# A change to a kernel

A Trainium2 kernel in Tile. Each change is traced through the code before it is run; then its result is given, and at the end why.

## The inputs

From the reference program:

~~~python
D_MODEL = 1024
BATCH = 1
SEQ = 1024
DEPTH = 2
DEC_BATCH = 8
DEC_SEQ = 8
PAST_LEN = 8192
PAGE_SIZE = 128
N_MIXERS = 2
N_CONV_LAYERS = (DEPTH + 1) // 2
N_GDN_LAYERS = DEPTH // 2
D_CONV = D_MODEL
CONV_A_WIDTH = 3
GDN_HEADS = 8
GDN_DK = 128
GDN_DV = 128
GDN_QK = GDN_HEADS * GDN_DK
GDN_VW = GDN_HEADS * GDN_DV
GDN_CONV_CH = 2 * GDN_QK + GDN_VW
GDN_CONV_WIDTH = 4
GDN_IN = GDN_CONV_CH + GDN_VW + 2 * GDN_HEADS
GDN_CHUNK = 64
ALPHA = (2 * DEPTH) ** 0.25
BETA_INIT = (8 * DEPTH) ** -0.25
LN_EPS = 1e-5
NORM_EPS = 1e-6
kernel_name = 'hybrid_shortconv_gdn_adaln_deepnorm_step'
_drawn_inputs = setup_inputs
def setup_inputs(seed: int = 0) -> dict:
    key = jax.random.key(seed)
    ks = jax.random.split(key, 24)
    nrm = lambda k, s, sc: jax.random.normal(k, s, jnp.float32) * sc
    dt = jnp.exp(jax.random.uniform(ks[18], (N_GDN_LAYERS, GDN_HEADS), jnp.float32, np.log(1e-3), np.log(1e-1)))
    return {
        'x_prompt': nrm(ks[0], (BATCH, SEQ, D_MODEL), 1.0),
        'x_sample': nrm(ks[1], (DEC_BATCH, DEC_SEQ, D_MODEL), 1.0),
        'state_conv_a': nrm(ks[2], (N_CONV_LAYERS, DEC_BATCH, CONV_A_WIDTH - 1, D_CONV), 0.5),
        'state_conv_b': nrm(ks[3], (N_GDN_LAYERS, DEC_BATCH, GDN_CONV_WIDTH - 1, GDN_CONV_CH), 1.0),
        'state_ssm_b': nrm(ks[4], (N_GDN_LAYERS, DEC_BATCH, GDN_HEADS, GDN_DK, GDN_DV), 0.1),
        'c_prompt': nrm(ks[5], (BATCH, D_MODEL), 1.0),
        'c_sample': nrm(ks[6], (DEC_BATCH, D_MODEL), 1.0),
        'w_mod': nrm(ks[7], (DEPTH, D_MODEL, 3 * D_MODEL), 0.5 * D_MODEL ** -0.5),
        'b_mod': nrm(ks[8], (DEPTH, 3 * D_MODEL), 0.01),
        'ln_g': 1.0 + nrm(ks[9], (DEPTH, D_MODEL), 0.02),
        'ln_b': nrm(ks[10], (DEPTH, D_MODEL), 0.02),
        'wa_in': nrm(ks[11], (N_CONV_LAYERS, D_MODEL, 4 * D_CONV), D_MODEL ** -0.5),
        'wa_conv': nrm(ks[12], (N_CONV_LAYERS, CONV_A_WIDTH, D_CONV), CONV_A_WIDTH ** -0.5),
        'wa_out': nrm(ks[13], (N_CONV_LAYERS, D_CONV, D_MODEL), BETA_INIT * D_CONV ** -0.5),
        'wb_in': nrm(ks[14], (N_GDN_LAYERS, D_MODEL, GDN_IN), D_MODEL ** -0.5),
        'wb_conv': nrm(ks[15], (N_GDN_LAYERS, GDN_CONV_WIDTH, GDN_CONV_CH), GDN_CONV_WIDTH ** -0.5),
        'wb_a_log': jnp.log(jax.random.uniform(ks[16], (N_GDN_LAYERS, GDN_HEADS), jnp.float32, 1.0, 16.0)),
        'wb_dt_bias': dt + jnp.log(-jnp.expm1(-dt)),
        'wb_norm': 1.0 + nrm(ks[17], (N_GDN_LAYERS, GDN_DV), 0.02),
        'wb_out': nrm(ks[19], (N_GDN_LAYERS, GDN_VW, D_MODEL), BETA_INIT * GDN_VW ** -0.5),
    }
def setup_inputs(seed=0):
    import zlib
    import numpy as np
    out = dict(_drawn_inputs(seed))
    spreads = {}
    factors = {'state_conv_a': 3.93, 'b_mod': 2.715, 'wb_norm': 8.0}
    for name, (base, spread) in spreads.items():
        noise = np.random.default_rng([zlib.crc32(name.encode()), seed]).standard_normal(out[name].shape)
        drawn = base * np.exp(spread * noise) if base else spread * noise
        out[name] = __import__('jax').numpy.asarray(drawn.astype(out[name].dtype))
    for name, factor in factors.items():
        out[name] = (out[name] * factor).astype(out[name].dtype)
    return out
~~~

## The kernel

This version passes the check below. Parts that the changes do not touch are left out, as marked.

~~~python
from contextlib import ExitStack
import concourse.bass as bass
import concourse.tile as tile
from concourse import mybir
from concourse._compat import with_exitstack
F32 = mybir.dt.float32
F32R = mybir.dt.float32r
F16 = mybir.dt.float16
BF16 = mybir.dt.bfloat16
I32 = mybir.dt.int32
AF = mybir.ActivationFunctionType
ALU = mybir.AluOpType
PSUM = bass.MemoryType.PSUM
DRAM = bass.MemoryType.DRAM
P = 128
D = 1024
KT = 8
SEQ = 1024
NB = 8
TS = 8
NS = NB * TS
NT = SEQ + NS
H = 8
ALPHA = 4.0 ** 0.25
LN_EPS = 1e-5
NORM_EPS = 1e-6
GROUPS = ((0, 384), (384, 384), (768, 320))
NEG = -1e30
SC = 1024.0
MARK = None
NPRE = 5
FINE = 2
LAT = 1.2
LATS = 2.0
QKV = 4.0
PHASE = 12.0
DOUBLE = ("qg", "vt", "kt", "att")
LEVELS = (2, 4, 8, 16, 32, 64)
CONSTS = {
    "cons": (("ident", P), ("lev", 64 * len(LEVELS)), ("bsel", NB)),
    "cong": (("tri", P), ("btri", P), ("bones", P), ("ones", P), ("lmask", P), ("lmasks", P), ("m1", P), ("strict", P)),
    "conm": (("sel", 16), ("selp", P), ("sels", NS)),
}
def const_width(group):
    return sum(w for _, w in CONSTS[group])
def const_view(t, name):
    for group in CONSTS.values():
        off = 0
        for n, w in group:
            if n == name:
                return t[:, off:off + w]
            off += w
    raise KeyError(name)
class Clocked:
    def __init__(self, engine):
        self.engine, self.now = engine, 0.0
    def count(self, out, rhs):
        n = 1
        for w in out.shape[1:]:
            n *= w
        self.now += n * (2 if rhs.dtype == F32 else 1) / 2400.0 + 0.002
    def matmul(self, out, lhsT, rhs, **kw):
        self.count(out, rhs)
        self.engine.matmul(out, lhsT=lhsT, rhs=rhs, **kw)
    def transpose(self, out, in_, identity):
        self.count(out, in_)
        self.engine.transpose(out=out, in_=in_, identity=identity)
def bc(ap, axis, shape):
    return ap.unsqueeze(axis).broadcast_to(shape)
@with_exitstack
def tile_trunk(ctx, tc, I, O):
    nc = tc.nc
    V, A, G, T, SY = nc.vector, nc.scalar, nc.gpsimd, Clocked(nc.tensor), nc.sync
    cst = ctx.enter_context(tc.tile_pool(name="cst", bufs=1))
    wpool = ctx.enter_context(tc.tile_pool(name="wpool", bufs=2))
    dram = ctx.enter_context(tc.tile_pool(name="dram", bufs=1, space=DRAM))
    uctx = ctx.enter_context(ExitStack())
    upool = uctx.enter_context(tc.tile_pool(name="upool", bufs=1))
    cons = cst.tile([P, const_width("cons")], F32, name="cons")
# ... lines 80 to 82 left out
    id16 = cst.tile([P, P], F16, name="id16")
    idsc = cst.tile([P, P], F16, name="idsc")
    m1 = cst.tile([P, P], F16, name="m1")
    strict = cst.tile([P, P], F16, name="strict")
    d_y = [dram.tile([KT, P, NT], F32, name=f"d_y{l}") for l in range(2)]
    d_x1 = dram.tile([NT, D], F32, name="d_x1")
    d_gate = dram.tile([2, P, D], F32, name="d_gate")
    d_rows = dram.tile([2, 68, P], F32, name="d_rows")
    d_L = dram.tile([17, P, 4 * P], F32, name="d_L")
    d_o = dram.tile([KT, P, NT], F32, name="d_o")
    sh = [cst.tile([P, KT, 9], F32, name=f"sh{l}") for l in range(2)]
    sc = [cst.tile([P, KT, 9], F32, name=f"sc{l}") for l in range(2)]
    bm = cst.tile([P, 2, 24], F32, name="bm")
    lng = cst.tile([P, KT], F32, name="lng")
    lnb = cst.tile([P, KT], F32, name="lnb")
    wac = cst.tile([P, KT, 3], F32, name="wac")
    wbc = cst.tile([P, 24, 4], F32, name="wbc")
    nrm = cst.tile([P, 1], F32, name="nrm")
    uh = [upool.tile([P, KT, w], F32R, name=f"uh{g}") for g, (_, w) in enumerate(GROUPS)]
    ul = [upool.tile([P, KT, w], F32R, name=f"ul{g}") for g, (_, w) in enumerate(GROUPS)]
    def split(hi, lo, src):
        A.activation(hi, src, AF.Copy)
        V.tensor_tensor(lo, src, hi.bitcast(F32), ALU.subtract)
    def load_w(src, m=P):
        wr = wpool.tile([P, KT, P], F32, name="wr", bufs=1)
        wh = wpool.tile([P, KT, P], F32R, name="wh")
        wl = wpool.tile([P, KT, P], F32R, name="wl")
        SY.dma_start(wr[:, :, :m], src)
        split(wh[:, :, :m], wl[:, :, :m], wr[:, :, :m])
        return wh, wl
    def mm_k(ps, wh, wl, g, k, m=P):
        w = GROUPS[g][1]
        s, e = k == 0, k == KT - 1
        T.matmul(ps[:m, :w], lhsT=wh[:, k, :m], rhs=uh[g][:, k, :], start=s, stop=False)
        T.matmul(ps[:m, :w], lhsT=wh[:, k, :m], rhs=ul[g][:, k, :], start=False, stop=False)
        T.matmul(ps[:m, :w], lhsT=wl[:, k, :m], rhs=uh[g][:, k, :], start=False, stop=e)
    def unit(pool, wh, wl, g, m=P):
        ps = pool.tile([P, 512], F32, name="g")
        for k in range(KT):
            mm_k(ps, wh, wl, g, k, m)
        return ps
    def unit_parts(ps, wh, wl, g):
        for k in range(KT):
            mm_k(ps, wh, wl, g, k)
            if k % FINE == FINE - 1 and k < KT - 1:
                yield
    def rsqrt(pool, x, n, tag, rows=P):
        y = pool.tile([P, n], F32, name=tag + "y")[:rows]
        t = pool.tile([P, n], F32, name=tag + "t")[:rows]
        V.tensor_scalar(t.bitcast(I32), x.bitcast(I32), 1, None, ALU.logical_shift_right)
        V.tensor_scalar(y.bitcast(I32), t.bitcast(I32), -1, 0x5f3759df, ALU.mult, ALU.add)
        for _ in range(3):
            V.tensor_tensor(t, y, x, ALU.mult)
            V.scalar_tensor_tensor(t, t, -0.5, y, ALU.mult, ALU.mult)
            V.scalar_tensor_tensor(y, t, 1.5, y, ALU.add, ALU.mult)
        return y
    def load_wo(l, k, pool):
        wr = wpool.tile([P, KT, P], F32, name="wr", bufs=1).rearrange("p a b -> p (a b)")
        woh = pool.tile([P, D], F32R, name="woh%d" % k)
        wol = pool.tile([P, D], F32R, name="wol%d" % k)
        SY.dma_start(wr, I["wo"][l, k])
        split(woh, wol, wr)
        return woh, wol
    def out_proj(l, wk, po, wo, gP, gS, finish, nb, ln_in=None):
        ys, pss, xts = {}, {}, {}
        def rows(t):
            return (P if t < KT else NS), t * P
        def load_x(t):
            n, o = rows(t)
            xt = xts[t] = wk.tile([P, D], F32, name="xt", bufs=3 if l else 2)
            src = (I["x_p"][o:o + n] if t < KT else I["x_s"]) if l == 0 else d_x1[o:o + n]
            SY.dma_start(xt[:n], src)
            if l == 1:
                G.tensor_tensor(xt[:n], xt[:n], ln_in[0][:n], ALU.mult)
                G.tensor_tensor(xt[:n], xt[:n], ln_in[1][:n], ALU.add)
        def load_y(t, hf):
            n, o = rows(t)
            yr = wk.tile([P, 4, P], F32, name="yr", bufs=3)
            yh = wk.tile([P, 4, P], F32R, name="yh", bufs=nb)
            yl = wk.tile([P, 4, P], F32R, name="yl", bufs=nb)
            SY.dma_start(yr[:, :, :n], d_y[l][4 * hf:4 * hf + 4, :, o:o + n].rearrange("k p t -> p k t"))
            split(yh[:, :, :n], yl[:, :, :n], yr[:, :, :n])
            ys[t, hf] = yh, yl
        def mm(t, hf, nhs=(0, 1)):
            n, o = rows(t)
            if t not in pss:
                pss[t] = po.tile([P, 2, 512], F32, name="po")
            yh, yl = ys[t, hf]
            for q in range(4):
                k = 4 * hf + q
                for lhs, w, a, b in ((yh, 0, True, False), (yh, 1, False, False), (yl, 0, False, True)):
                    for nh in nhs:
                        T.matmul(pss[t][:n, nh], lhsT=lhs[:, q, :n], rhs=wo[k][w][:, 512 * nh:512 * nh + 512],
                                 start=(k == 0 and a), stop=(k == KT - 1 and b))
        def norm(t):
# ... lines 178 to 180 left out
            st = wk.tile([P, 2, 6], F32, name="st", bufs=2)
            mv = wk.tile([P, 2], F32, name="mv", bufs=2)
            ve = wk.tile([P, 1], F32, name="ve", bufs=2)
            nm = wk.tile([P, 1], F32, name="nm", bufs=2)
            for nh in range(2):
                c = slice(512 * nh, 512 * nh + 512)
                tmp = wk.tile([P, 512], F32, name="tmp", bufs=2)
# ... lines 188 to 222 left out
    with ExitStack() as actx:
        ast = actx.enter_context(tc.tile_pool(name="ast", bufs=1))
        gateP = ast.tile([P, D], F32, name="gateP")
        gateS = ast.tile([P, D], F32, name="gateS")
        sA = ExitStack()
        aw = sA.enter_context(tc.tile_pool(name="aw", bufs=2))
        pa = sA.enter_context(tc.tile_pool(name="pa", bufs=6, space=PSUM))
        st_a = aw.tile([P, KT, NB, 2], F32, name="st_a", bufs=1)
        cap = aw.tile([P, KT, 2], F32, name="cap", bufs=1)
        cas = aw.tile([P, KT, NB, 2], F32, name="cas", bufs=1)
        sM = ExitStack()
        mp = sM.enter_context(tc.tile_pool(name="mod", bufs=2, side="right"))
        pm = sM.enter_context(tc.tile_pool(name="pm", bufs=1, space=PSUM))
        cT = mp.tile([P, KT, 9], F32, name="cT", bufs=1)
        csT = mp.tile([P, KT, 32], F32, name="csT", bufs=1)
# ... lines 238 to 241 left out
        conm = mp.tile([P, const_width("conm")], F32, name="conm", bufs=1)
# ... lines 243 to 246 left out
        def mod_part(l, j):
            ps = pm.tile([P, 512], F32, name="mps")
            for half in range(2):
                wm = mp.tile([P, 4, 512], F32, name="wm", bufs=3)
                SY.dma_start(wm, I["wm"][l, j, :, 4 * half:4 * half + 4, :])
                for q in range(4):
                    T.matmul(ps[32 * q:32 * q + 32, :], lhsT=csT[:, 4 * half + q, :], rhs=wm[:, q, :],
                             start=(half == 0), stop=(half == 1), skip_group_check=True)
            part = mp.tile([P, 512], F32, name="part")
            A.activation(part, ps, AF.Copy)
            return part
        def mod_cols(l, j):
            part = mod_part(l, j)
            ps = pm.tile([P, 4, 16], F32, name="mp2")
            for q in range(4):
                T.matmul(ps[:, q, 0:9], lhsT=part[:, q * P:(q + 1) * P], rhs=const_view(conm, "sel")[:, 0:9], start=True, stop=True)
            for q, dst in ((0, sh[l]), (2, sc[l])):
                b0 = (0 if q == 0 else KT) + 2 * j
                V.tensor_tensor(dst[:, 2 * j:2 * j + 2, :], ps[:, q:q + 2, 0:9],
                                bc(bm[:, l, b0:b0 + 2], 2, [P, 2, 9]), ALU.add)
            V.tensor_scalar(sc[l][:, 2 * j:2 * j + 2, :], sc[l][:, 2 * j:2 * j + 2, :], 1.0, None, ALU.add)
        def mod_gate(l, j, gp, gs):
            part = mod_part(l, 4 + j)
            bg = mp.tile([P, 512], F32, name="bg", bufs=1)
            SY.dma_start(bg, I["b_mod"][l, 2 * D + 512 * j:2 * D + 512 * (j + 1)].partition_broadcast(P))
            c = slice(512 * j, 512 * j + 512)
            ps = pm.tile([P, 512], F32, name="mp2")
            T.matmul(ps, lhsT=const_view(conm, "selp"), rhs=part, start=True, stop=True)
            V.tensor_tensor(gp[:, c], ps, bg, ALU.add)
            ps = pm.tile([P, 512], F32, name="mp2")
            T.matmul(ps[:NS], lhsT=const_view(conm, "sels"), rhs=part, start=True, stop=True)
            V.tensor_tensor(gs[:NS, c], ps[:NS], bg[:NS], ALU.add)
        W0 = []
        first = [[pa.tile([P, 512], F32, name="g") for _ in range(3)] for _ in range(2)]
        for j in range(4):
# ... lines 282 to 284 left out
            for k in (2 * j, 2 * j + 1):
                xr = mp.tile([P, NT], F32, name="xr")
                uf = mp.tile([P, NT], F32, name="uf")
# ... lines 288 to 301 left out
        def chan_a(j, pre=None):
            get = {}
            def gemm(kind, i, g):
                if pre is not None and i < 2:
                    return pre[i][g]
                if i not in get:
                    get[i] = load_w(I["wa"][4 * j + i])
                return unit(pa, get[i][0], get[i][1], g)
            sz = aw.tile([P, NT], F32, name="sz")
            cs = aw.tile([P, NT], F32, name="cs")
            xb = aw.tile([P, 1106], F32, name="xb")
            acc = aw.tile([P, 1104], F32, name="acc", bufs=1)
# ... lines 314 to 350 left out
        g1P = mp.tile([P, NT], F32, name="xr")[:, :D]
        g1S = mp.tile([P, NT], F32, name="uf")[:, :D]
# ... lines 353 to 357 left out
        wop = actx.enter_context(tc.tile_pool(name="wop", bufs=1, side="right"))
# ... lines 359 to 368 left out
        wk = sO.enter_context(tc.tile_pool(name="wkA", bufs=1))
        po = sO.enter_context(tc.tile_pool(name="poA", bufs=3, space=PSUM))
        ptr = sO.enter_context(tc.tile_pool(name="ptr", bufs=2, space=PSUM))
        gp = wk.tile([P, KT, 9], F32, name="gp", bufs=1)
        bp = wk.tile([P, KT, 9], F32, name="bp", bufs=1)
# ... lines 374 to 376 left out
        def finish_a(t, n, o, xh):
            SY.dma_start(d_x1[o:o + n], xh[:n])
            g, off = (t // 3, (t % 3) * P) if t < KT else (2, 2 * P)
            for hf in range(2):
                tp = ptr.tile([P, 512], F32, name="g")
                uf = wk.tile([P, 4, P], F32, name="uf", bufs=2)
# ... lines 383 to 398 left out
    with ExitStack() as bctx:
        gc = bctx.enter_context(tc.tile_pool(name="gc", bufs=1))
        pgb = bctx.enter_context(tc.tile_pool(name="pgb", bufs=2, space=PSUM))
        pt = bctx.enter_context(tc.tile_pool(name="pt", bufs=2, space=PSUM))
        psc = bctx.enter_context(tc.tile_pool(name="psc", bufs=1, space=PSUM))
        st_b = gc.tile([P, 24, NB, 3], F32, name="st_b")
        cbp = gc.tile([P, 24, 3], F32, name="cbp")
        cbs = gc.tile([P, 24, NB, 3], F32, name="cbs")
        SY.dma_start(st_b, I["st_b"])
        beta = gc.tile([P, 68], F32, name="beta")
        neg = gc.tile([P, 68], F32, name="neg")
        ktf = gc.tile([P, 68], F32, name="ktf")
        Gc = gc.tile([P, 2, 68], F32, name="Gc")
        egl = gc.tile([P, 68], F32, name="egl")
        bsc = gc.tile([P, 68], F32, name="bsc")
        bis = gc.tile([P, 68], F32, name="bis")
        sB = ExitStack()
        bw = sB.enter_context(tc.tile_pool(name="bw", bufs=1))
        sB2 = ExitStack()
        bw2 = sB2.enter_context(tc.tile_pool(name="bw2", bufs=1))
        gt = tc.tile_pool(name="gt", bufs=1)
        gtp = gt.__enter__()
        def gates():
            cong = gtp.tile([P, const_width("cong")], F32, name="cong")
# ... lines 423 to 425 left out
            def tmp(name, w=68):
                return gtp.tile([P, w], F32, name=name)
            ba = bw.tile([P, 1152], F32, name="xb", bufs=2)[:16]
            adt = gtp.tile([P, 2, 8], F32, name="adt")
# ... lines 430 to 436 left out
            ps = pt.tile([P, 9, 16], F32, name="t0")
            for c in range(9):
                T.transpose(out=ps[:, c, :], in_=ba[:, c * P:(c + 1) * P], identity=ident[:16, :16])
            X = gtp.tile([P, 2, 68], F32, name="X")
            AD = gtp.tile([P, 2, 68], F32, name="AD")
# ... lines 442 to 466 left out
            ps = pt.tile([P, 2, 68], F32, name="t1")
# ... lines 468 to 475 left out
            pr = pt.tile([P, 2, P], F32, name="t0")
            T.transpose(out=pr[:68, 0], in_=Gc[:, 0], identity=ident)
            T.transpose(out=pr[:68, 1], in_=eg, identity=ident)
            rows = gtp.tile([68, 2, P], F32, name="rows")
# ... lines 480 to 489 left out
            for q in range(17):
                rb = gtp.tile([P, 4, P], F32, name="rb", bufs=2)
                SY.dma_start(rb, d_rows[0, 4 * q:4 * q + 4, :].partition_broadcast(P))
                for u in range(4):
                    V.scalar_tensor_tensor(rb[:, u], rb[:, u], Gc[:, 0, 4 * q + u:4 * q + u + 1],
                                           const_view(cong, "lmask" if q < 16 else "lmasks"), ALU.subtract, ALU.min)
                A.activation(rb, rb, AF.Exp)
                SY.dma_start(d_L[q], rb.rearrange("p u t -> p (u t)"))
                yield 2
        def silu_s(dst, acc):
            av = acc[:, 1024:1112].rearrange("p (b t) -> p b t", t=11)
            A.activation(dst.rearrange("p (b t) -> p b t", t=TS), av[:, :, 3:11], AF.Silu)
        heads = {}
        def qkv(h, w):
            p, hp = h // 2, h % 2
            hs = slice(64 * hp, 64 * hp + 64)
            if w == 0:
                if hp == 0:
                    heads[-1 - p] = (bw2.tile([P, 1, 2, P], F32, name="kqs", bufs=2), bw2.tile([P, P], F32, name="vss", bufs=2))
                heads[h] = ([bw.tile([P, 4, 2, P], F32, name="kq%d" % hf, bufs=2) for hf in range(2)], [])
            kq, vT = heads[h]
            kqs, vss = heads[-1 - p]
            if w == 2:
                vT += [bw2.tile([P, 512], F32, name="vT%d" % hf) for hf in range(2)]
            ci = 8 * w + h
            wh, wl = load_w(I["wb"][3 * h + w])
            xb = bw.tile([P, 1152], F32, name="xb", bufs=2)[:, :1115]
            acc = bw.tile([P, 1112], F32, name="acc")
# ... lines 518 to 520 left out
            for g, (o, n) in enumerate(GROUPS):
                ps = pgb.tile([P, 512], F32, name="g")
# ... lines 523 to 536 left out
            for hf in range(2):
                a = acc[:, 512 * hf:512 * hf + 512]
                if w == 2:
                    A.activation(vT[hf], a, AF.Silu)
                else:
                    A.activation(kq[hf][:, :, 1 - w], a.rearrange("p (c t) -> p c t", t=P), AF.Silu)
            silu_s(vss[:, hs] if w == 2 else kqs[:, 0, 1 - w, hs], acc)
            if w == 2:
                done(("gemm", h), QKV)
            if h == H - 1 and w == 2:
                SY.dma_start(O["cb_p"], cbp)
                SY.dma_start(O["cb_s"], cbs)
        def gate_z(h):
            wh, wl = load_w(I["wb"][24 + h])
            sz = bw.tile([P, 1152], F32, name="xb", bufs=2)
            ot = bw.tile([P, 1112], F32, name="acc")[:, :NT]
            SY.dma_start(ot, d_o[h])
            for g, (o, n) in enumerate(GROUPS):
                ps = pgb.tile([P, 512], F32, name="g")
                yield from unit_parts(ps, wh, wl, g)
                A.activation(sz[:, o:o + n], ps[:, :n], AF.Silu)
                yield
            G.tensor_tensor(ot, ot, sz[:, :NT], ALU.mult)
            SY.dma_start(d_y[1][h], ot)
        def transp(src_list, tg, dst=None):
            ps = pt.tile([P, 4, P], F32, name=tg)
            for c, s in enumerate(src_list):
                T.transpose(out=ps[:, c], in_=s, identity=ident)
            return ps
        def sumsq(ps, nu, tag, x):
            sq = bw.tile([P, 4], F32, name=tag)
            for c in range(nu):
                junk = bw.tile([P, P], BF16, name="junk%d" % x)
                A.activation(junk, ps[:, c], AF.Square, accum_out=sq[:, c:c + 1])
            return sq
        def part(t, s, i):
            return t.rearrange("p c (n two s) -> p (c n) two s", two=2, s=s)[:, :, i]
        def prep(r, nu, kq, vT, col, Lsrc, eGsrc, levels, x, pool):
            tg = "t%d" % (x % 2)
            three = ((0, 0), (1, 0), (0, 1))
            def new(name, shape=(P, nu, P), dt=F32):
                own = name in ("Lt", "tmp", "AH", "DH", "EH", "Y", "YH", "W")
                nb = 2 if name in DOUBLE and x == 1 else 1
                return (bw2 if own and pool is bw else pool).tile(list(shape), dt, name="%s%d" % (name, x), bufs=nb)
# ... lines 581 to 589 left out
            r["qg"] = qg
            ps = transp([kq[:, c, 0] for c in range(nu)], tg)
            sk = sumsq(ps, nu, "sk%d" % x, x)
            V.tensor_scalar(sk[:, :nu], sk[:, :nu], NORM_EPS, None, ALU.add)
            rk = rsqrt(bw, sk[:, :nu], nu, "rk%d" % x)
            kn = new("tmp")
            V.tensor_tensor(kn, ps[:, :nu], bc(rk, 2, [P, nu, P]), ALU.mult)
            yield 0.2
            G.tensor_tensor(qg, kq[:, :, 1], qg, ALU.mult)
            ps = transp(vT, tg)
            vt = new("vt")
            A.activation(vt, ps[:, :nu], AF.Copy)
            r["vt"] = vt
            if nu > 1:
                done(("vt",) + r["id"])
            kt = new("kt")
            G.tensor_tensor(kt, kn, bc(ktf[:, col:col + nu], 2, [P, nu, P]), ALU.mult)
            r["kt"] = kt
            yield 4.0
            ps = transp([kn[:, c] for c in range(nu)], tg)
            A.activation(kq[:, :, 0], ps[:, :nu], AF.Copy)
            yield 0.9
            AT = new("tmp")
            att = new("att")
            r["att"] = att
            for c0 in range(0, nu, 2):
                m = min(2, nu - c0)
                ps = pt.tile([P, 2, 2, P], F32, name=tg)
                for c in range(c0, c0 + m):
                    T.matmul(ps[:, c - c0].rearrange("p a t -> p (a t)"), lhsT=kq[:, c, 0],
                             rhs=kq[:, c].rearrange("p a t -> p (a t)"), start=True, stop=True)
                    V.scalar_tensor_tensor(AT[:, c], ps[:, c - c0, 0], bsc[:, col + c:col + c + 1], Lt[:, c], ALU.mult, ALU.mult)
                V.tensor_tensor(att[:, c0:c0 + m], ps[:, :m, 1], Lt[:, c0:c0 + m], ALU.mult)
            AH = new("AH", (P, 2, nu, P), F16)
            DH = new("DH", (P, 2, nu, P), F16)
            EH = new("EH", (P, 2, nu, P), F16)
            f = "p a c t -> p (a c) t"
            A.activation(AH[:, 0], AT, AF.Copy)
            G.tensor_copy(DH[:, 0], bc(idsc, 1, [P, nu, P]))
            G.memset(DH[:, 1], 0.0)
            V.tensor_tensor(AH[:, 1], AT, AH[:, 0], ALU.subtract)
            V.tensor_tensor(EH.rearrange(f), AH.rearrange(f), bc(m1, 1, [P, 2 * nu, P]), ALU.mult)
            V.tensor_tensor(EH[:, 0], EH[:, 0], bc(idsc, 1, [P, nu, P]), ALU.add)
            G.tensor_tensor(AH.rearrange(f), AH.rearrange(f), bc(strict, 1, [P, 2 * nu, P]), ALU.mult)
            ps = transp([kq[:, c, 1] for c in range(nu)], tg)
            r["sq"] = sumsq(ps, nu, "sq%d" % x, x)
            yield 3.5
            def flip(src, dst, s, i):
                pe = pt.tile([P, 2, 4, 64], F32, name=tg)
                rhs = part(id16.unsqueeze(1), s, i)
                for a in range(2):
                    for c in range(nu):
                        T.matmul(pe[:, a, c].rearrange("p (n s) -> p n s", s=s), lhsT=src[:, a, c], rhs=rhs, start=True, stop=True)
                for a in range(2):
                    A.activation(part(dst[:, a], s, i), pe[:, a, :nu].rearrange("p c (n s) -> p (c n) s", s=s), AF.Copy)
            flip(EH, DH, 1, 0)
            yield 1.0
            for s in levels:
                lv = lev[:, 64 * LEVELS.index(s):64 * LEVELS.index(s) + 64]
                ps = pt.tile([P, 4, 64], F32, name=tg)
# ... lines 650 to 654 left out
                Y = new("Y", (P, nu, 64))
                YH = new("YH", (P, 2, nu, 64), F16)
                V.tensor_tensor(Y, ps[:, :nu], bc(lv, 1, [P, nu, 64]), ALU.mult)
                if s > 2:
                    flip(DH, EH, s // 2, 1)
                A.activation(YH[:, 0], Y, AF.Copy)
                V.tensor_tensor(YH[:, 1], Y, YH[:, 0], ALU.subtract)
                yield 1.4
                ps = pt.tile([P, 4, 64], F32, name=tg)
                if s < 64:
                    for c in range(nu):
                        for a, b in three:
                            T.matmul(ps[:, c], lhsT=EH[:, a, c], rhs=YH[:, b, c], start=a + b == 0, stop=b == 1)
                    w = ps[:, :nu].rearrange("p c (n s) -> p (c n) s", s=s)
                    A.activation(part(DH[:, 0], s, 0), w, AF.Copy, scale=1.0 / SC)
                    V.scalar_tensor_tensor(part(DH[:, 1], s, 0), w, 1.0 / SC, part(DH[:, 0], s, 0), ALU.mult, ALU.subtract)
                    yield 1.0
            if nu > 1 and r["id"][0]:
                yield from until(("scan", r["id"][0] - 1, x))
            E = new("E")
            if s < 64:
                flip(DH, EH, s, 1)
            G.tensor_tensor(E, EH[:, 0], EH[:, 1], ALU.add)
            if s == 64:
                for c in range(nu):
                    for a, b in three:
                        T.matmul(ps[:64, c], lhsT=YH[:, b, c], rhs=EH[:, a, c, 64:], start=a + b == 0, stop=b == 1)
                A.activation(E[:64, :, 64:], ps[:64, :nu], AF.Copy, scale=1.0 / SC)
            r["E"] = E
            yield 1.0
        def norm_out(r, ops, store):
            nu, x = r["nu"], r["x"]
            so = sumsq(ops, nu, "so%d" % x, x)
            V.tensor_scalar(so[:, :nu], so[:, :nu], 1.0 / P, NORM_EPS * NORM_EPS * P, ALU.mult, ALU.add)
            V.scalar_tensor_tensor(so[:, :nu], r["sq"][:, :nu], NORM_EPS * P, so[:, :nu], ALU.mult, ALU.add)
            f = rsqrt(bw, so[:, :nu], nu, "f%d" % x)
            os_ = r["qg"]
            V.tensor_tensor(os_, ops[:, :nu], bc(f, 2, [P, nu, P]), ALU.mult)
            if nu > 1:
                done(("read",) + r["id"])
            yield 3.5
            ps = transp([os_[:, c] for c in range(nu)], r["tg"])
            oT = r["kt"] if nu > 1 else r["qg"]
            A.activation(oT, ps[:, :nu], AF.Copy, scale=nrm)
            store(oT)
        def scan(h, hf, r):
            ops = psc.tile([P, 4, P], F32, name="o")
            col = r["col"]
            S = heads.get(("S", h))
            for c in range(4):
                ps = psc.tile([P, 4, P], F32, name="s")
                if S is None:
                    R = r["vt"][:, c]
                else:
                    T.matmul(ps[:, 0], lhsT=r["kq"][:, c, 0], rhs=S, start=True, stop=True)
                    R = bw.tile([P, P], F32, name="R", bufs=2)
                    V.scalar_tensor_tensor(R, ps[:, 0], neg[:, col + c:col + c + 1], r["vt"][:, c], ALU.mult, ALU.add)
                    yield 0.55
                T.matmul(ps[:, 1], lhsT=r["E"][:, c], rhs=R, start=True, stop=True)
                vn = bw.tile([P, P], F32, name="vn", bufs=2)
                V.tensor_scalar(vn, ps[:, 1], bis[:, col + c:col + c + 1], None, ALU.mult)
                yield 0.55
                T.matmul(ps[:, 2], lhsT=r["kt"][:, c], rhs=vn, start=True, stop=True)
                Sn = bw.tile([P, P], F32, name="S", bufs=2)
                if S is None:
                    V.tensor_copy(Sn, ps[:, 2])
                else:
                    V.scalar_tensor_tensor(Sn, S, egl[:, col + c:col + c + 1], ps[:, 2], ALU.mult, ALU.add)
                    T.matmul(ops[:, c], lhsT=r["qg"][:, c], rhs=S, start=True, stop=False)
                T.matmul(ops[:, c], lhsT=r["att"][:, c], rhs=vn, start=S is None, stop=True)
                S = Sn
                yield 0.55
            heads["S", h] = S
            if hf == 1:
                SY.dma_start(O["s_p"][h], S)
            done(("scan", h, hf))
            yield 0.0
            yield from norm_out(r, ops, lambda oT: SY.dma_start(d_o[h, :, 512 * hf:512 * hf + 512], oT.rearrange("p u t -> p (u t)")))
            done(("norm", h, hf))
        def sample(p):
            kqs, vss = heads[-1 - p]
            r = {}
            def load_s0(hp):
                s0 = pools[0].tile([P, NB, P], F32, name="S0")
                SY.dma_start(s0, I["s0"][:, 2 * p + hp].rearrange("b k v -> k b v"))
                return s0
            yield from prep(r, 1, kqs, [vss], 64 + p, d_L[16, :, p * P:(p + 1) * P], d_rows[1, 64 + p:65 + p, :], (2, 4), 2, pools[0])
            col, tg = r["col"], r["tg"]
            x = pools[0].tile([P, 4, P], F32, name="vx")[:, :2].rearrange("p a (h t) -> p a h t", h=2)
            G.tensor_copy(x[:, 0].rearrange("p h t -> p (h t)"), kqs[:, 0, 0])
            G.tensor_copy(x[:, 1].rearrange("p h t -> p (h t)"), r["qg"][:, 0])
            ks = pools[0].tile([P, 4, P], F32, name="vx")[:, :2].rearrange("p a (h t) -> p a h t", h=2)
            for hp in range(2):
                s0 = load_s0(hp)
                yield 3
                kS = pt.tile([P, 2, NS], F32, name=tg)
                for b in range(NB):
                    ts = slice(b * TS, b * TS + TS)
                    T.matmul(kS[:, :, ts], lhsT=s0[:, b], rhs=x[:, :, hp, ts], start=True, stop=True)
                A.activation(ks[:, :, hp], kS, AF.Copy)
            yield 1
            ks = ks.rearrange("p a h t -> p a (h t)")
            tp = pt.tile([P, P], F32, name=tg)
            T.transpose(out=tp, in_=ks[:, 0], identity=ident)
            R = pools[0].tile([P, P], F32, name="Rs")
            V.scalar_tensor_tensor(R, tp, neg[:, col:col + 1], r["vt"][:, 0], ALU.mult, ALU.add)
            yield 1
            tp = pt.tile([P, P], F32, name=tg)
            T.matmul(tp, lhsT=r["E"][:, 0], rhs=R, start=True, stop=True)
            vn = pools[0].tile([P, P], F32, name="Rs")
            V.tensor_scalar(vn, tp, bis[:, col:col + 1], None, ALU.mult)
            yield 1
            tp = pt.tile([P, P], F32, name=tg)
            T.matmul(tp, lhsT=ks[:, 1], rhs=ident, start=True, stop=False)
            T.matmul(tp, lhsT=r["att"][:, 0], rhs=vn, start=False, stop=True)
            ops = r["new"]("os")
            A.activation(ops[:, 0], tp, AF.Copy)
            def store(oT):
                for hp in range(2):
                    SY.dma_start(d_o[2 * p + hp, :, SEQ:NT], oT[:, 0, 64 * hp:64 * hp + 64])
            yield from norm_out(r, ops, store)
            done(("sample", p))
            for hp in range(2):
                s0 = load_s0(hp)
                yield 4
                G.tensor_tensor(s0, s0, bc(r["gl"][:, NB * hp:NB * hp + NB], 2, [P, NB, P]), ALU.mult)
                rr = slice(64 * hp, 64 * hp + 64)
                for bb in range(2):
                    vx = pools[0].tile([P, 4, P], F32, name="vx")
                    V.tensor_tensor(vx[rr], bc(vn[rr], 1, [64, 4, P]), bc(bsel[rr, 4 * bb:4 * bb + 4], 2, [64, 4, P]), ALU.mult)
                    ps = pt.tile([P, 4, P], F32, name=tg)
                    T.matmul(ps.rearrange("p b v -> p (b v)"), lhsT=r["kt"][rr, 0],
                             rhs=vx[rr].rearrange("p b v -> p (b v)"), start=True, stop=True)
                    V.tensor_tensor(s0[:, 4 * bb:4 * bb + 4], s0[:, 4 * bb:4 * bb + 4], ps, ALU.add)
                    yield 3
                SY.dma_start(O["s_s"][:, 2 * p + hp].rearrange("b k v -> k b v"), s0)
            done(("sampled", p))
        chains, waiting, fillers = [], [], [[], []]
        finished = set()
        def start(gen, lat=0.0, scale=1.0):
            chains.append([T.now + lat, len(finished), gen, scale])
        def when(keys, make, lat=0.0, scale=1.0):
            waiting.append((set(keys), make, lat, scale))
        def done(key, lat=0.0):
            finished.add(key)
            for w in list(waiting):
                if w[0] <= finished:
                    waiting.remove(w)
                    start(w[1](), w[2] + lat, w[3])
        def until(*keys):
            while not set(keys) <= finished:
                yield 0.3
        def prep_half(h, hf):
            kq, vT = heads[h]
            r = heads[h, hf] = {"id": (h, hf)}
            u0 = 8 * h + 4 * hf
            yield from prep(r, 4, kq[hf], [vT[hf][:, c * P:(c + 1) * P] for c in range(4)], u0,
                            d_L[2 * h + hf], d_rows[1, u0:u0 + 4, :], LEVELS, hf, bw)
            done(("prep", h, hf))
        def early_wo():
            sB2.close()
            wop = octx.enter_context(tc.tile_pool(name="wopB", bufs=1, side="right"))
            for k in range(NPRE):
                wo.append(load_wo(1, k, wop))
                yield 2.0
        def all_gates():
            yield from gates()
            gt.__exit__(None, None, None)
            pools.append(sB2.enter_context(tc.tile_pool(name="sp", bufs=1)))
            done("gates")
# ... lines 825 to 828 left out
        for h in range(H):
            for w in range(3):
# ... lines 831 to 837 left out
                fillers[0].append((set(need), qkv, (h, w)))
            fillers[1].append(({("norm", h, 0), ("norm", h, 1), ("sample", h // 2)}, gate_z, (h,)))
            for hf in range(2):
                need = [("gemm", h)]
                if h:
                    need.append(("prep", h - 1, hf))
                if h > hf:
                    need.append(("norm", h - 1 - hf, hf))
                when(need, lambda h=h, hf=hf: prep_half(h, hf), PHASE * hf, LAT)
                need = [("prep", h, hf)]
                if hf or h:
                    last = (h, 0) if hf else (h - 1, 1)
                    need += [("scan",) + last, ("read",) + last]
                when(need, lambda h=h, hf=hf: scan(h, hf, heads[h, hf]), 0.0, LAT)
            if h % 2:
                need = [("gemm", h), "gates", ("prep", h, 0)]
                if h > 1:
                    need.append(("sampled", h // 2 - 1))
                when(need, lambda h=h: sample(h // 2), 0.0, LATS)
        when([("prep", H - 1, 0), ("prep", H - 1, 1), ("sampled", H // 2 - 1)], early_wo)
        filler = None
        while chains or filler or fillers[0] or fillers[1]:
            chains.sort(key=lambda v: (v[0], v[1]))
            if not filler:
                for q in fillers:
                    if q and q[0][0] <= finished:
                        _, make, args = q.pop(0)
                        filler = make(*args)
                        break
            if chains and (chains[0][0] <= T.now or not filler):
                cur = chains[0]
                T.now = max(T.now, cur[0])
                if MARK:
                    MARK(cur[2], nc)
                try:
                    lat = next(cur[2])
                    cur[0] = T.now + lat * cur[3]
                except StopIteration:
                    chains.remove(cur)
            else:
                assert filler, (finished, waiting, fillers)
                if MARK:
                    MARK(filler, nc)
# ... lines 881 to 886 left out
    with ExitStack() as fctx:
        wk = fctx.enter_context(tc.tile_pool(name="wkB", bufs=1))
        po = fctx.enter_context(tc.tile_pool(name="poB", bufs=4, space=PSUM))
        for k in range(NPRE, KT):
            wo.append(load_wo(1, k, wk))
        gP = wk.tile([P, D], F32, name="gP")
        gS = wk.tile([P, D], F32, name="gS")
# ... lines 894 to 896 left out
        for n in ("ln_g", "ln_b"):
            for l in range(2):
                t = wk.tile([P, D], F32, name="%s%d" % (n, l))
                SY.dma_start(t, I[n][l].partition_broadcast(P))
                lnv.append(t)
        def finish_b(t, n, o, xh):
            G.tensor_tensor(xh[:n], xh[:n], lnv[1][:n], ALU.mult)
            V.tensor_tensor(xh[:n], xh[:n], lnv[3][:n], ALU.add)
            SY.dma_start(O["y_p"][o:o + n] if t < KT else O["y_s"], xh[:n])
        out_proj(1, wk, po, wo, gP, gS, finish_b, 6, (lnv[0], lnv[2]))
_OUT = (("y_p", (SEQ, D)), ("y_s", (NS, D)), ("ca_p", (P, KT, 2)), ("cb_p", (P, 24, 3)), ("s_p", (H, P, P)),
# ... lines 908 to 936 left out
def kernel(**inputs):
# ... lines 938 to 941 left out
    def cols(w, order=None):
        n = w.shape[-1] // P
        t = w.reshape(KT, P, n, P)
        if order is not None:
            t = t[:, :, order]
        return np.ascontiguousarray(t.transpose(2, 1, 0, 3))
# ... lines 948 to 981 left out
    I = {k: nc.dram_tensor(f"in_{k}_dram", v.shape, mybir.dt.from_np(v.dtype), kind="ExternalInput").ap() for k, v in arr.items()}
    O = {k: nc.dram_tensor(f"out_{i}_dram", s, F32, kind="ExternalOutput").ap() for i, (k, s) in enumerate(_OUT)}
# ... lines 984 to 998 left out
~~~

## The check

Each version is built for the chip and then run in the instruction-level simulator with its race detector on. The run must end, and the outputs must be finite and agree with the reference within bounds. A version can fail by a data race, a semaphore race, a deadlock, NaN or inf, wrong values, a read of memory that it has not written, or a refusal by the build. The simulator fills memory that was never written with NaN and refuses most reads of bytes that still belong to an earlier tile. Tile gives a tile its slot at its first write; tiles of one tag take their slots in the order in which the code first writes them, while other ready work may be reordered; a deadlock over slots is found when the kernel is built. The race detector takes semaphore waits and drains, with what follows from them, as order. Queue order serves between TensorE's matmuls and transposes, except in the row-tile case below; on another engine it does not order a compute instruction's write after an earlier compute instruction's read, whatever the distance. It also counts as data races, when nothing orders them, two engines on one PSUM bank and 32-partition quadrant, reads included; two matmuls from different row tiles of one tiling mode into one bank and quadrant; and two Pool instructions in which different Q7 cores both read or both write the same 16 partitions, the cores being counted from each operand's start partition. A wait on an engine's compute instruction covers its earlier compute instructions. Most reads of SBUF or PSUM bytes last written under another tensor's name are refused, padding included.

## Change 1, to the kernel above

~~~diff
--- before.py
+++ after.py
@@ -30,8 +30,7 @@
 MARK = None
 NPRE = 5
 FINE = 2
-LAT = 1.2
-LATS = 2.0
+SLACK = 0.0
 QKV = 4.0
 PHASE = 12.0
 DOUBLE = ("qg", "vt", "kt", "att")
@@ -51,26 +50,40 @@
                 return t[:, off:off + w]
             off += w
     raise KeyError(name)
-class Clocked:
-    def __init__(self, engine):
-        self.engine, self.now = engine, 0.0
-    def count(self, out, rhs):
-        n = 1
-        for w in out.shape[1:]:
-            n *= w
-        self.now += n * (2 if rhs.dtype == F32 else 1) / 2400.0 + 0.002
-    def matmul(self, out, lhsT, rhs, **kw):
-        self.count(out, rhs)
-        self.engine.matmul(out, lhsT=lhsT, rhs=rhs, **kw)
-    def transpose(self, out, in_, identity):
-        self.count(out, in_)
-        self.engine.transpose(out=out, in_=in_, identity=identity)
+class Clock:
+    ready = {}
+    PRICE = {"T": (0.002, 0.0, 0.0, 0.12), "V": (0.06, 1.05e-3, 0.07, 0.13), "A": (0.1, 0.72e-3, 0.0, 0.18),
+             "G": (0.1, 1.9e-3, 0.0, 0.16), "D": (0.0, 0.0, 0.0, 2.2)}
+    def __init__(self, engine, kind):
+        self.engine, self.kind, self.now = engine, kind, 0.0
+    def __getattr__(self, name):
+        call = getattr(self.engine, name)
+        def run(*args, **kw):
+            aps = [x for x in (kw.get("out"), *args, kw.get("accum_out")) if hasattr(x, "free_size")]
+            aps += [x for k, x in kw.items() if k not in ("out", "accum_out") and hasattr(x, "free_size")]
+            fixed, each, psum, seen = self.PRICE[self.kind]
+            n = aps[0].free_size()
+            t = fixed + each * n + (psum if any(x.space == PSUM for x in aps[1:]) else 0.0)
+            if self.kind == "T":
+                t += n * (2 if aps[-1].dtype == F32 else 1) / 2400.0
+            start = max([self.now if self.kind != "D" else 0.0] + [self.ready.get(x.name, 0.0) for x in aps])
+            if self.kind == "D":
+                start = max(start, self.queue.now)
+                t = n * 5e-4
+            else:
+                self.now = start + t
+            for x in [aps[0]] + [x for x in (kw.get("accum_out"),) if x is not None]:
+                self.ready[x.name] = start + t + seen
+            return call(*args, **kw)
+        return run
 def bc(ap, axis, shape):
     return ap.unsqueeze(axis).broadcast_to(shape)
 @with_exitstack
 def tile_trunk(ctx, tc, I, O):
     nc = tc.nc
-    V, A, G, T, SY = nc.vector, nc.scalar, nc.gpsimd, Clocked(nc.tensor), nc.sync
+    V, A, G, T, SY = (Clock(e, k) for e, k in ((nc.vector, "V"), (nc.scalar, "A"), (nc.gpsimd, "G"), (nc.tensor, "T"), (nc.sync, "D")))
+    SY.queue = T
+    Clock.ready.clear()
     cst = ctx.enter_context(tc.tile_pool(name="cst", bufs=1))
     wpool = ctx.enter_context(tc.tile_pool(name="wpool", bufs=2))
     dram = ctx.enter_context(tc.tile_pool(name="dram", bufs=1, space=DRAM))
@@ -495,7 +508,7 @@
                                            const_view(cong, "lmask" if q < 16 else "lmasks"), ALU.subtract, ALU.min)
                 A.activation(rb, rb, AF.Exp)
                 SY.dma_start(d_L[q], rb.rearrange("p u t -> p (u t)"))
-                yield 2
+                yield rb
         def silu_s(dst, acc):
             av = acc[:, 1024:1112].rearrange("p (b t) -> p b t", t=11)
             A.activation(dst.rearrange("p (b t) -> p b t", t=TS), av[:, :, 3:11], AF.Silu)
@@ -542,7 +555,7 @@
                     A.activation(kq[hf][:, :, 1 - w], a.rearrange("p (c t) -> p c t", t=P), AF.Silu)
             silu_s(vss[:, hs] if w == 2 else kqs[:, 0, 1 - w, hs], acc)
             if w == 2:
-                done(("gemm", h), QKV)
+                done(("gemm", h), Clock.ready[kq[1].name] - T.now)
             if h == H - 1 and w == 2:
                 SY.dma_start(O["cb_p"], cbp)
                 SY.dma_start(O["cb_s"], cbs)
@@ -594,7 +607,7 @@
             rk = rsqrt(bw, sk[:, :nu], nu, "rk%d" % x)
             kn = new("tmp")
             V.tensor_tensor(kn, ps[:, :nu], bc(rk, 2, [P, nu, P]), ALU.mult)
-            yield 0.2
+            yield 0.0
             G.tensor_tensor(qg, kq[:, :, 1], qg, ALU.mult)
             ps = transp(vT, tg)
             vt = new("vt")
@@ -605,10 +618,10 @@
             kt = new("kt")
             G.tensor_tensor(kt, kn, bc(ktf[:, col:col + nu], 2, [P, nu, P]), ALU.mult)
             r["kt"] = kt
-            yield 4.0
+            yield kn
             ps = transp([kn[:, c] for c in range(nu)], tg)
             A.activation(kq[:, :, 0], ps[:, :nu], AF.Copy)
-            yield 0.9
+            yield kq
             AT = new("tmp")
             att = new("att")
             r["att"] = att
@@ -633,7 +646,7 @@
             G.tensor_tensor(AH.rearrange(f), AH.rearrange(f), bc(strict, 1, [P, 2 * nu, P]), ALU.mult)
             ps = transp([kq[:, c, 1] for c in range(nu)], tg)
             r["sq"] = sumsq(ps, nu, "sq%d" % x, x)
-            yield 3.5
+            yield EH
             def flip(src, dst, s, i):
                 pe = pt.tile([P, 2, 4, 64], F32, name=tg)
                 rhs = part(id16.unsqueeze(1), s, i)
@@ -643,7 +656,7 @@
                 for a in range(2):
                     A.activation(part(dst[:, a], s, i), pe[:, a, :nu].rearrange("p c (n s) -> p (c n) s", s=s), AF.Copy)
             flip(EH, DH, 1, 0)
-            yield 1.0
+            yield DH, AH
             for s in levels:
                 lv = lev[:, 64 * LEVELS.index(s):64 * LEVELS.index(s) + 64]
                 ps = pt.tile([P, 4, 64], F32, name=tg)
@@ -659,7 +672,7 @@
                     flip(DH, EH, s // 2, 1)
                 A.activation(YH[:, 0], Y, AF.Copy)
                 V.tensor_tensor(YH[:, 1], Y, YH[:, 0], ALU.subtract)
-                yield 1.4
+                yield YH, EH
                 ps = pt.tile([P, 4, 64], F32, name=tg)
                 if s < 64:
                     for c in range(nu):
@@ -668,7 +681,7 @@
                     w = ps[:, :nu].rearrange("p c (n s) -> p (c n) s", s=s)
                     A.activation(part(DH[:, 0], s, 0), w, AF.Copy, scale=1.0 / SC)
                     V.scalar_tensor_tensor(part(DH[:, 1], s, 0), w, 1.0 / SC, part(DH[:, 0], s, 0), ALU.mult, ALU.subtract)
-                    yield 1.0
+                    yield DH
             if nu > 1 and r["id"][0]:
                 yield from until(("scan", r["id"][0] - 1, x))
             E = new("E")
@@ -681,7 +694,7 @@
                         T.matmul(ps[:64, c], lhsT=YH[:, b, c], rhs=EH[:, a, c, 64:], start=a + b == 0, stop=b == 1)
                 A.activation(E[:64, :, 64:], ps[:64, :nu], AF.Copy, scale=1.0 / SC)
             r["E"] = E
-            yield 1.0
+            yield E
         def norm_out(r, ops, store):
             nu, x = r["nu"], r["x"]
             so = sumsq(ops, nu, "so%d" % x, x)
@@ -692,7 +705,7 @@
             V.tensor_tensor(os_, ops[:, :nu], bc(f, 2, [P, nu, P]), ALU.mult)
             if nu > 1:
                 done(("read",) + r["id"])
-            yield 3.5
+            yield os_
             ps = transp([os_[:, c] for c in range(nu)], r["tg"])
             oT = r["kt"] if nu > 1 else r["qg"]
             A.activation(oT, ps[:, :nu], AF.Copy, scale=nrm)
@@ -709,11 +722,11 @@
                     T.matmul(ps[:, 0], lhsT=r["kq"][:, c, 0], rhs=S, start=True, stop=True)
                     R = bw.tile([P, P], F32, name="R", bufs=2)
                     V.scalar_tensor_tensor(R, ps[:, 0], neg[:, col + c:col + c + 1], r["vt"][:, c], ALU.mult, ALU.add)
-                    yield 0.55
+                    yield R
                 T.matmul(ps[:, 1], lhsT=r["E"][:, c], rhs=R, start=True, stop=True)
                 vn = bw.tile([P, P], F32, name="vn", bufs=2)
                 V.tensor_scalar(vn, ps[:, 1], bis[:, col + c:col + c + 1], None, ALU.mult)
-                yield 0.55
+                yield vn
                 T.matmul(ps[:, 2], lhsT=r["kt"][:, c], rhs=vn, start=True, stop=True)
                 Sn = bw.tile([P, P], F32, name="S", bufs=2)
                 if S is None:
@@ -723,7 +736,7 @@
                     T.matmul(ops[:, c], lhsT=r["qg"][:, c], rhs=S, start=True, stop=False)
                 T.matmul(ops[:, c], lhsT=r["att"][:, c], rhs=vn, start=S is None, stop=True)
                 S = Sn
-                yield 0.55
+                yield Sn
             heads["S", h] = S
             if hf == 1:
                 SY.dma_start(O["s_p"][h], S)
@@ -746,24 +759,24 @@
             ks = pools[0].tile([P, 4, P], F32, name="vx")[:, :2].rearrange("p a (h t) -> p a h t", h=2)
             for hp in range(2):
                 s0 = load_s0(hp)
-                yield 3
+                yield s0, x
                 kS = pt.tile([P, 2, NS], F32, name=tg)
                 for b in range(NB):
                     ts = slice(b * TS, b * TS + TS)
                     T.matmul(kS[:, :, ts], lhsT=s0[:, b], rhs=x[:, :, hp, ts], start=True, stop=True)
                 A.activation(ks[:, :, hp], kS, AF.Copy)
-            yield 1
+            yield ks
             ks = ks.rearrange("p a h t -> p a (h t)")
             tp = pt.tile([P, P], F32, name=tg)
             T.transpose(out=tp, in_=ks[:, 0], identity=ident)
             R = pools[0].tile([P, P], F32, name="Rs")
             V.scalar_tensor_tensor(R, tp, neg[:, col:col + 1], r["vt"][:, 0], ALU.mult, ALU.add)
-            yield 1
+            yield R
             tp = pt.tile([P, P], F32, name=tg)
             T.matmul(tp, lhsT=r["E"][:, 0], rhs=R, start=True, stop=True)
             vn = pools[0].tile([P, P], F32, name="Rs")
             V.tensor_scalar(vn, tp, bis[:, col:col + 1], None, ALU.mult)
-            yield 1
+            yield vn
             tp = pt.tile([P, P], F32, name=tg)
             T.matmul(tp, lhsT=ks[:, 1], rhs=ident, start=True, stop=False)
             T.matmul(tp, lhsT=r["att"][:, 0], rhs=vn, start=False, stop=True)
@@ -776,7 +789,7 @@
             done(("sample", p))
             for hp in range(2):
                 s0 = load_s0(hp)
-                yield 4
+                yield s0
                 G.tensor_tensor(s0, s0, bc(r["gl"][:, NB * hp:NB * hp + NB], 2, [P, NB, P]), ALU.mult)
                 rr = slice(64 * hp, 64 * hp + 64)
                 for bb in range(2):
@@ -786,21 +799,25 @@
                     T.matmul(ps.rearrange("p b v -> p (b v)"), lhsT=r["kt"][rr, 0],
                              rhs=vx[rr].rearrange("p b v -> p (b v)"), start=True, stop=True)
                     V.tensor_tensor(s0[:, 4 * bb:4 * bb + 4], s0[:, 4 * bb:4 * bb + 4], ps, ALU.add)
-                    yield 3
+                    yield s0
                 SY.dma_start(O["s_s"][:, 2 * p + hp].rearrange("b k v -> k b v"), s0)
             done(("sampled", p))
         chains, waiting, fillers = [], [], [[], []]
         finished = set()
-        def start(gen, lat=0.0, scale=1.0):
-            chains.append([T.now + lat, len(finished), gen, scale])
-        def when(keys, make, lat=0.0, scale=1.0):
-            waiting.append((set(keys), make, lat, scale))
+        def at(what):
+            if isinstance(what, tuple):
+                return max(at(x) for x in what)
+            return T.now + what if isinstance(what, float) else Clock.ready[what.name]
+        def start(gen, lat=0.0):
+            chains.append([T.now + lat, len(finished), gen])
+        def when(keys, make, lat=0.0):
+            waiting.append((set(keys), make, lat))
         def done(key, lat=0.0):
             finished.add(key)
             for w in list(waiting):
                 if w[0] <= finished:
                     waiting.remove(w)
-                    start(w[1](), w[2] + lat, w[3])
+                    start(w[1](), w[2] + lat)
         def until(*keys):
             while not set(keys) <= finished:
                 yield 0.3
@@ -843,17 +860,17 @@
                     need.append(("prep", h - 1, hf))
                 if h > hf:
                     need.append(("norm", h - 1 - hf, hf))
-                when(need, lambda h=h, hf=hf: prep_half(h, hf), PHASE * hf, LAT)
+                when(need, lambda h=h, hf=hf: prep_half(h, hf), PHASE * hf)
                 need = [("prep", h, hf)]
                 if hf or h:
                     last = (h, 0) if hf else (h - 1, 1)
                     need += [("scan",) + last, ("read",) + last]
-                when(need, lambda h=h, hf=hf: scan(h, hf, heads[h, hf]), 0.0, LAT)
+                when(need, lambda h=h, hf=hf: scan(h, hf, heads[h, hf]))
             if h % 2:
                 need = [("gemm", h), "gates", ("prep", h, 0)]
                 if h > 1:
                     need.append(("sampled", h // 2 - 1))
-                when(need, lambda h=h: sample(h // 2), 0.0, LATS)
+                when(need, lambda h=h: sample(h // 2))
         when([("prep", H - 1, 0), ("prep", H - 1, 1), ("sampled", H // 2 - 1)], early_wo)
         filler = None
         while chains or filler or fillers[0] or fillers[1]:
@@ -870,8 +887,7 @@
                 if MARK:
                     MARK(cur[2], nc)
                 try:
-                    lat = next(cur[2])
-                    cur[0] = T.now + lat * cur[3]
+                    cur[0] = at(next(cur[2])) + SLACK
                 except StopIteration:
                     chains.remove(cur)
             else:
~~~

### Trace

**1. Hunks.**
- Constants: `LAT`, `LATS` go, `SLACK = 0.0` comes; no memory touched.
- `Clocked` becomes `Clock`, which wraps all five engines. `SY.queue = T` and `ready.clear()` are added.
- gates: `yield 2` becomes `yield rb`.
- qkv: the latency of `done(("gemm", h), ...)` is read from `ready[kq[1].name]`.
- prep: yields name `kn`, `kq`, `EH`, `(DH, AH)`, `(YH, EH)`, `DH`, `E`.
- norm_out, scan, sample: yields name `os_`, `R`, `vn`, `Sn`, `(s0, x)`, `ks`, `s0`.
- Scheduler: `at` is added; `scale` leaves `start`, `when` and `done`.
- No shape, pool, tag, bank, operand or explicit semaphore is altered. Only the order in which generators emit code can change.

**2. Does the wrapper still issue the same instruction?** `run` ends in `return call(*args, **kw)` with untouched arguments. For `T.matmul(ps, lhsT=..., rhs=..., start=...)`, positional `ps` is `aps[0]` and `rhs` is `aps[-1]`. For `T.transpose(out=..., in_=..., identity=...)`, `kw.get("out")` comes first and `identity` last. `accum_out` is excluded from the second list and added once. A float or enum has no `free_size`. `G.memset(DH[:, 1], 0.0)` gives one AP, and `aps[1:]` is empty, which `any` accepts. The DMA branch reads `self.queue`, set directly after construction and before any DMA. The pass-through closes for the printed calls.

**3. Is every yielded name a key of `ready`?**
- `rb` is written by DMA, V and A.
- `kn` is the output of `V.tensor_tensor(kn, ...)`, and `kq` of `A.activation(kq[:, :, 0], ...)`.
- `EH` is written through `EH.rearrange(f)`, a view of the same tensor. `DH` and `AH` are written by G and A.
- `YH` is written by A and V. `E` is written by `G.tensor_tensor(E, ...)` at every level set.
- `os_` is `r["qg"]`, written by V just before. `R`, `vn` and `Sn` are written just before their yields; the first trip (`S is None`) writes `Sn` with `tensor_copy` and skips `yield R`.
- In sample, `s0` comes from a DMA, `x` from `G.tensor_copy` through slices, and `ks` from A.
- `kq[1]` at w=2 was written by the w=0 and w=1 calls through `kq[hf][:, :, 1 - w]`.

If several buffers shared one name, only the estimated time would shift. This closes.

**4. Does `at` meet an int?** It handles tuple, float, or an object with `.name`. Printed chain yields that stay are `0.0`, `0.3` in `until`, and `2.0` in `early_wo`, all floats. The integers of gates and sample (2, 1, 3, 4) are all replaced. The bare yields of `unit_parts` and `gate_z` belong to fillers. Left-out lines of gates and prep may yield too; they are unchanged and no claim is made on them.

**5. Which tiles are protected by keys when emission moves?** Take h=3.
- prep(3,0) needs norm(2,0), so single-buffered `qg0`, `kt0`, `att0`, `vt0` have had their last read emitted.
- prep(3,1) needs norm(1,1). Those four names have two buffers at x=1, so head 2's set survives.
- `E1` has one slot, and `until(("scan", 2, 1))` comes before its allocation.
- scan(3,0) needs scan and read of (2,1), so `o`, `s`, `S`, `R` and `vn` follow one another.

PSUM tags `t0` and `t1` are allocated and consumed inside one segment between yields. The last level's `ps` at s=64 is created before `until`, but its first write comes after it, and a slot is taken at first write. These close.

**6. Is anything held only by time?** `sumsq` creates `sq1` in `bw` with one slot. prep(h,1) writes it before its level loop, while norm_out(h-1,1) reads `r["sq"]`. The keys of prep(h,1) are gemm h, prep(h-1,1) and norm(h-2,1); none is read(h-1,1). If the new `sq1` were emitted before the old norm_out, its first write would wait for that read. The old norm_out's `so1` needs a `junk1` tile, whose turn comes after the new sumsq's `junk1`, written by the same blocked activation. That is a slot cycle. At x=0, norm(h-1,0) closes the same question.

**7. Can the new clock produce that order?** When prep(h-1,1) completes, scan(h-1,1) is ready at once if scan(h-1,0) is read. prep(h,1) is held by `PHASE * hf` = 12. `start` still adds this.
- A scan step in the model: matmul 128·2/2400 + 0.002 = 0.109, seen 0.12; V 0.06 + 0.134 + 0.07 = 0.264, seen 0.13. That is about 0.62. Four trips of three steps give about 7.5. The so1 sumsq adds four activations of about 0.19, with little else before the sq read, so about 9 in all.
- prep(h,1) reaches `sq1` after 12 plus its own segments: four transposes (0.44), squares (0.8), rsqrt of eleven small V operations (0.7), the multiply (0.67), then the `kq` round trip. That is 15 or more.

The old values were about 12·0.55·1.2 = 7.9 for the scan, against 12 + 1.2·(0.2 + 4.0 + 0.9) = 18.1. The margin narrows from about 10 to about 6 but keeps its sign without contention.

**8. Contention.** V is now a modelled queue. A filler qkv adds conv work, and a prep segment adds several microseconds of V; each scan step waits behind `V.now`. With a backlog of 1 per V step the scan grows by about 8, near the margin. prep(h,1) waits behind the same `V.now`, though at fewer points. A late scan(h-1,0) would also shift it. The exact order needs the left-out parts of qkv and prep, so a flip is possible but not shown.

**9. Race side.** No `tile_critical` and no hand-made wait is printed. `ps[:, 0]`, `ps[:, 1]` and `ps[:, 2]` in scan share a bank, but each trip's accesses remain in one generator and Tile tracks by bank. Accumulation into `ops[:, c]` is a start/stop pair with no yield between. The Trainium skill's PSUM page says a first matmul clears the bank's written bits and leaves data alone, so finished columns of `ops` stay readable.

**10. Tail.** `early_wo` closes `sB2` on prep(7,0), prep(7,1) and sampled(3). The scan reads `kt`, `qg`, `att`, `vt` and `E`, which `new` keeps in `bw` because none is in the `own` list. The last `vT`, in `bw2`, is consumed before prep finishes. Those guards are keys and do not move with the clock.

**11. Weighing.** The arithmetic emitted is unchanged, keys exist for every printed yield, and most buffers are guarded by keys. The riskiest access is the single-slot `sq1` written by prep(h,1) ahead of norm_out(h-1,1). `PHASE * hf`, still added by `start`, holds it back, with a modelled margin of about 6 when V is free. If that failed, the result would be a slot deadlock at build. The forecast is a pass, with that deadlock as the main alternative.

Verdict before the run: it passes the check (chance of passing: 70 in 100).

### Result

The version deadlocked.

~~~text
DeadlockException: Deadlock detected!
Tile qg1_7827 (needed by I-7828, InstDMACopy from kernel.py::77) is waiting for a slot of tag 'qg1' (without tag= or offset=, a tile's tag is its name) of pool 'bw' (bufs=2); all of that tag's slots are held by qg1_5149, qg1_6360.
Tile qg2_9836 (needed by I-9837, InstDMACopy from kernel.py::77) is waiting for a slot of tag 'qg2' (without tag= or offset=, a tile's tag is its name) of pool 'sp' (bufs=1); all of that tag's slots are held by qg2_7167.
Tile DH1_7963 (needed by I-7966, InstTensorCopy from kernel.py::77) is waiting for a slot of tag 'DH1' (without tag= or offset=, a tile's tag is its name) of pool 'bw2' (bufs=1); all of that tag's slots are held by DH1_6484.
Tile sq1_6498 (needed by I-6500, InstActivation from kernel.py::77) is waiting for a slot of tag 'sq1' (without tag= or offset=, a tile's tag is its name) of pool 'bw' (bufs=1); all of that tag's slots are held by sq1_5315.
Tile qg0_7793 (needed by I-7794, InstDMACopy from kernel.py::77) is waiting for a slot of tag 'qg0' (without tag= or offset=, a tile's tag is its name) of pool 'bw' (bufs=1); all of that tag's slots are held by qg0_6326.
Tile Lt1_9012 (needed by I-9013, InstDMACopy from kernel.py::77) is waiting for a slot of tag 'Lt1' (without tag= or offset=, a tile's tag is its name) of pool 'bw2' (bufs=1); all of that tag's slots are held by Lt1_7825.
Tile Lt0_8978 (needed by I-8979, InstDMACopy from kernel.py::77) is waiting for a slot of tag 'Lt0' (without tag= or offset=, a tile's tag is its name) of pool 'bw2' (bufs=1); all of that tag's slots are held by Lt0_7791.
Tile DH0_9142 (needed by I-9145, InstTensorCopy from kernel.py::77) is waiting for a slot of tag 'DH0' (without tag= or offset=, a tile's tag is its name) of pool 'bw2' (bufs=1); all of that tag's slots are held by DH0_7925.
[cut]
~~~

## Trying a fix

Step 6 found this: `sq1_6498` waits for the one slot held by `sq1_5315`; `qg1_6360` and `qg1_5149` belong to the same two preps. The changed yields flipped step 7's order. The write needs the previous head's `read` key, without more SBUF. The message is cut.

~~~diff
--- before.py
+++ after.py
@@ -645,4 +645,6 @@
             V.tensor_tensor(EH[:, 0], EH[:, 0], bc(idsc, 1, [P, nu, P]), ALU.add)
             G.tensor_tensor(AH.rearrange(f), AH.rearrange(f), bc(strict, 1, [P, 2 * nu, P]), ALU.mult)
+            if nu > 1 and r["id"][0]:
+                yield from until(("read", r["id"][0] - 1, x))
             ps = transp([kq[:, c, 1] for c in range(nu)], tg)
             r["sq"] = sumsq(ps, nu, "sq%d" % x, x)
~~~

The new `sq1` is now emitted only after `norm_out` has emitted its read of the old one, whatever the clock says. That read depends on earlier preps and scans, never on the waiting prep, so the generators cannot wait in a circle. No PSUM tile is open at the wait, and no space is added. A second time-held order in left-out lines, such as `gates` filling `d_L` before prep reads it, remains the main risk. Chance of passing: 82 in 100.

The patched version passed the check.

The run confirms that the missing `read` key was the fault; the patched version was not run on a chip. The wait also puts the emission of the level loop of prep(h,1) behind the older head's read. With one `sq1` slot that order was needed already, since the loop is emitted after the `sq1` write; a second `sq1` slot could free it. At x=0 the wait is redundant, since norm(h-1,0) covers it. The forecast's risk about `d_L` guessed at left-out lines.

## Why change 1 failed

The check's rule decides the case: tiles of one tag take slots in the order in which the code writes them, and a slot that is never released is found as a deadlock at build. The slot of `sq` stays needed until norm_out of the same head reads it. Before the change, only estimated time, from the fixed delays of the yields together with start delays such as `PHASE * hf`, put that read ahead of the next head's write.

On a chip. The build stops while the instructions are being ordered, so no program exists and nothing reaches a chip.

The trace in hindsight. Step 6 found the missing key and the slot cycle, but steps 7 and 11 dismissed them. Step 7 wrote "scan(h-1,1) is ready at once if scan(h-1,0) is read" and set an idle-engine sum of about 9 against 15 or more. The `if` was never tested. The printed `need += [("scan",) + last, ("read",) + last]` makes the scan wait on its predecessor, while prep(h,1) waited on scan(h-1,1) only at `until`, after its `sq1` write, and never on its read. The patched version puts a wait for that read before the write.

Step 8 reckoned contention growth of about 8, already more than the margin of about 6 from step 7, yet called it "near the margin" and went on. The growth was also undercounted: each of the four trips at hf=1 has three V results (`R`, `vn`, `Sn`), so a backlog of 1 per V step gives about 12. The printed `self.now = start + t` shows V work from every chain delaying each of them. The exact emission order was not derived, but a guard resting on an estimate closes nothing.

Step 5's key checks hold for the tiles it lists, but step 11's "most buffers are guarded by keys" carried that comfort over to the one that was not.

To carry over. When a change alters the latencies that order interleaved generators, list every tile still to be read across a yield and check that a completion key, or enough `bufs`, covers its slot. If only estimated time separates the next write from the last read, the order may flip. The flip is a slot deadlock where that read needs something that comes only after the blocked write, as the `junk1` turn does here.
